# A change to a kernel

A Trainium2 kernel in raw Bass. Each change is traced through the code before it is run; then its result is given, and at the end why.

## The inputs

From the reference program:

~~~python
D_MODEL = 1024
BATCH = 1
SEQ = 1024
DEPTH = 1
DEC_BATCH = 1
DEC_SEQ = 32
PAST_LEN = 1024
CHUNK = 64
HA = 8
DKA = 128
DVA = 128
CONV_W = 4
QK_A = HA * DKA
VA = HA * DVA
C_CONV = 2 * QK_A + VA
HB = 8
DHB = 64
WB = HB * DHB
BAND_CHUNKS = 8
BAND_PAST = BAND_CHUNKS * CHUNK
REL_MIN = -(CHUNK - 1)
REL_MAX = 128
N_REL = REL_MAX - REL_MIN + 1
O_Z = C_CONV
O_B = O_Z + VA
O_A = O_B + HA
O_QKV_B = O_A + HA
O_GATE = O_QKV_B + 3 * WB
N_IN = O_GATE + 2 * D_MODEL
N_GROUPS = 4
EXP_PER_GROUP = 4
N_EXPERTS = N_GROUPS * EXP_PER_GROUP
D_EXPERT = 256
TOP_K = 2
ALPHA = (2 * DEPTH) ** 0.25
BETA_INIT = (8 * DEPTH) ** -0.25
LN_EPS = 1e-5
RMS_EPS = 1e-6
kernel_name = 'hybrid_streaming_encoder_step'
~~~

The reference program's inputs, by name, type and shape:

~~~text
x_prompt: float32 [1, 1024, 1024]
x_sample: float32 [1, 32, 1024]
c_prompt: float32 [1, 1024]
c_sample: float32 [1, 1024]
state_conv_a: float32 [1, 1, 3, 3072]
state_gdn: float32 [1, 1, 8, 128, 128]
cache_k_b: float32 [1, 1, 512, 8, 64]
cache_v_b: float32 [1, 1, 512, 8, 64]
ln_in_g: float32 [1024]
ln_in_b: float32 [1024]
w_mod: float32 [1, 1024, 6144]
b_mod: float32 [1, 6144]
w_in: float32 [1, 1024, 7696]
conv_w: float32 [1, 4, 3072]
a_log: float32 [1, 8]
dt_bias: float32 [1, 8]
gdn_norm_w: float32 [1, 128]
rel_bias: float32 [1, 8, 192]
w_up_a: float32 [1, 1024, 1024]
w_up_b: float32 [1, 512, 1024]
w_out: float32 [1, 1024, 1024]
ln1_g: float32 [1, 1024]
ln1_b: float32 [1, 1024]
w_rg: float32 [1, 1024, 4]
b_rg: float32 [1, 4]
w_re: float32 [1, 1024, 16]
b_re: float32 [1, 16]
w_gate_e: float32 [1, 16, 1024, 256]
w_up_e: float32 [1, 16, 1024, 256]
w_down_e: float32 [1, 16, 256, 1024]
ln2_g: float32 [1, 1024]
ln2_b: float32 [1, 1024]
~~~

## The kernel

This version passes the check below. Parts that the changes do not touch are left out, as marked.

~~~python
from contextlib import ExitStack
import numpy as np
import concourse.bass as bass
from concourse import mybir
F32 = mybir.dt.float32
F32R = mybir.dt.float32r
ALU = mybir.AluOpType
ACT = mybir.ActivationFunctionType
AX = mybir.AxisListType
P = 128
D = 1024
KD = D // P
PR = 1024
SR = 32
ROWS = PR + SR
TILES = PR // P + 1
PAD = TILES * P
NJ = 3
NW = ROWS // NJ
PIN = PR - 2 * NW
HA = 8
CH = 64
# ... lines 23 to 29 left out
PAIRS = HB // 2
BAND = 512
KT = BAND // P + 1
# ... lines 33 to 37 left out
MAXCH = 32
TCH = MAXCH + 4
RING = 4
TAB_E, TAB_S, TAB_END, TAB_N = 0, TCH, 2 * TCH, 2 * TCH + NE
# ... lines 42 to 68 left out
        self.nc, self.ctx, self.d = nc, ctx, dram
# ... lines 70 to 86 left out
def sb(nc, ctx, name, shape, dtype=F32):
    return ctx.enter_context(nc.sbuf_tensor(name, shape, dtype))
def plain(ap):
    return ap.bitcast(F32)
def split_matmul(pe, out, lhsT, rhs, start, stop):
    (lh, ll), (rh, rl) = lhsT, rhs
    pe.matmul(out, lh, rh, start=start, stop=False)
    pe.matmul(out, lh, rl, start=False, stop=False)
    return pe.matmul(out, ll, rh, start=False, stop=stop)
# ... lines 96 to 101 left out
def phase_entry(nc, c):
    d = c.d
    COLS = 512
# ... lines 105 to 107 left out
    TAB, FIRST, W = d["table"].shape[1], P - CH, KT * P
# ... lines 109 to 111 left out
    with ExitStack() as ctx:
# ... lines 113 to 118 left out
        mod = [sb(nc, ctx, f"mod{i}", [P, COLS]) for i in range(2)]
# ... lines 120 to 141 left out
        stat_done, std_done, xn, turned, xT_in, hx_done, sx_done, last_done, hi_done, hi_v, lo_done = (
            c.sem("n_" + n) for n in ("stat", "std", "xn", "turned", "xTin", "hx", "sx", "last", "hi", "hiv", "lo"))
# ... lines 144 to 146 left out
        with nc.Block() as block:
            @block.sync
            def _(sp):
# ... lines 150 to 177 left out
                for lo, hi in ((C_ID + 1, C_M16), (C_M16 + 1, NCONST)):
                    sp.dma_start(c.consts[:, lo:hi, :], d["consts"][:, lo:hi, :]).then_inc(rest_in, 16)
                sp.wait_ge(tab_out, 16)
                for h in range(HB):
                    row = d["table"][h, 0:W]
                    sp.dma_start(d["toeplitz"][h], bass.AP(row.tensor, row.offset, [[1, P], [1, W]])).then_inc(c.toep, 16)
                sp.wait_ge(rest_in, 32)
            @block.scalar
            def _(act):
# ... lines 187 to 198 left out
                def weights(w):
                    act.wait_ge(g_raw, 16 * (w + 1))
                    act.activation(c.w2[w][0][:, :, :], c.wraw[:, :, :], ACT.Copy).then_inc(g_high, 1)
                def modulation(q):
# ... lines 203 to 205 left out
                    act.activation(mod[q % 2][:, :], psm[:, :], ACT.Copy).then_inc(m_taken, 1)
# ... lines 207 to 242 left out
                for n in range(NJ):
                    act.wait_ge(b_ready, n + 1)
                    act.activation(rT[:, n * NW:(n + 1) * NW], pb[n], ACT.Copy).then_inc(b_taken, 1)
# ... lines 246 to 337 left out
            def _(dve):
# ... lines 339 to 379 left out
                def weights(w):
                    dve.wait_ge(g_high, w + 1)
                    hi, lo = c.w2[w]
                    dve.tensor_tensor(lo[:, :, :], c.wraw[:, :, :], plain(hi[:, :, :]), ALU.subtract).then_inc(g_split, 1)
                def low(k):
# ... lines 385 to 388 left out
                    hi, lo = (m[:, k, :] for m in c.hT)
                    dve.tensor_tensor(lo, xT[:, k, :], plain(hi), ALU.subtract).then_inc(lo_done, 1)
                dve.wait_ge(tab_in, 16)
                end = FIRST + NREL
                for lo, hi, src in ((0, FIRST, tab[:, 0:1].to_broadcast([HB, FIRST])), (FIRST, end, tab[:, :]),
                                    (end, TAB, tab[:, NREL - 1:NREL].to_broadcast([HB, TAB - end]))):
                    dve.tensor_scalar(tab8[:, lo:hi], src, INV, None, ALU.mult).then_inc(tab_made, 1)
# ... lines 396 to 433 left out
def phase_deltanet(nc, c):
# ... lines 435 to 444 left out
    QB, KB, VB, ZB = range(4)
# ... lines 446 to 466 left out
    def slot_steps(h, n):
        per = 4 if h == HA - 1 else 6 if h in (-1, HA - 2) else 8
        total = start(h + 1) - start(h)
        lo, hi = (min(per * i, 3 * i + 6 if h == HA - 1 else total, total) for i in (n, n + 1))
# ... lines 471 to 480 left out
    use, count = {}, [0] * NGRP
# ... lines 482 to 491 left out
    with ExitStack() as ctx:
# ... lines 493 to 495 left out
        wraw, w2 = c.wraw, c.w2
# ... lines 497 to 521 left out
        S = [buf(f"S{i}", [P, P]) for i in range(2)]
# ... lines 523 to 531 left out
        bank = [c.banks[:, i, :] for i in range(8)]
        pj, stg, ob, sw = (bank[0], bank[6]), bank[1:4], bank[4:6], bank[7]
# ... lines 534 to 570 left out
        with nc.Block() as block:
            @block.sync
            def _(sp):
                for dst, src in ((cw, d["conv_w"]), (cst, d["conv_state"])):
                    sp.dma_start(dst[:, :, :, :], src).then_inc(s["small"], 16)
# ... lines 576 to 594 left out
                for h in range(-1, HA):
# ... lines 596 to 608 left out
                    if h == HA - 1:
                        sp.wait_ge(s["pj_taken"], 2 + NJ * (jobs.index((h, VB)) + 1))
# ... lines 611 to 616 left out
                    sp.dma_start(d["ya"][h], yat[:, 0:ROWS]).then_inc(c.ya_out, 16)
# ... lines 618 to 620 left out
            def _(act):
                def high(w):
# ... lines 623 to 625 left out
                    if w > 2:
                        act.wait_ge(s["pj_ready"], NJ * (w - 2))
                    act.activation(w2[w % 2][0][:, :, :], wraw[:, :, :], ACT.Copy).then_inc(s["w_high"], 1)
                def take(i):
                    (h, b), j = jobs[i // NJ], i % NJ
                    if i >= NJ:
                        act.wait_ge(s["pj_ready"], i + 1 - NJ)
# ... lines 633 to 637 left out
                    else:
# ... lines 639 to 642 left out
                        elif j < 2:
                            x = act.activation(raw[b][:, CW - 1 + j * NW:CW - 1 + (j + 1) * NW], src[:, 0:NW], ACT.Copy)
                        else:
                            act.activation(raw[b][:, SOFF - CW + 1:SOFF], cst[:, h, b, :], ACT.Copy)
                            act.activation(raw[b][:, SOFF:SOFF + SR], src[:, PIN:NW], ACT.Copy)
                            act.activation(c.tail[:, h, b, 0:3], src[:, PIN - 3:PIN], ACT.Copy)
                            act.activation(c.tail[:, h, b, 3:6], src[:, NW - 3:NW], ACT.Copy)
                            x = act.activation(raw[b][:, CW - 1 + 2 * NW:CW - 1 + PR], src[:, 0:PIN], ACT.Copy)
                    x.then_inc(s["pj_taken"], 1)
                    if j == NJ - 1:
                        high(i // NJ + 2)
                def tap(a, b):
                    act.wait_ge(s["pj_taken"], 2 + NJ * (jobs.index((a, b)) + 1))
                    if a > 0:
                        last = "T_V" if b == VB else "QK"
                        act.wait_ge(full[NGRP - 1], use[a - 1, last, NGRP - 1] + 1)
# ... lines 659 to 662 left out
                def silu(a, b):
                    act.wait_ge(s[f"conv{b}"], a + 1)
                    act.activation(f[b][:, 0:PR], f[b][:, 0:PR], ACT.Silu)
                    act.activation(f[b][:, PR:ROWS], f[b][:, SCONV:SCONV + SR], ACT.Silu).then_inc(s["actv"], 1)
# ... lines 667 to 669 left out
                def prep(a):
                    if a > 0:
                        tap(a, QB)
                    yield
                    silu(a, KB)
                    yield
                    act.wait_ge(s["dm_min"], a + 1)
                    act.activation(Dm[:, :], Dm[:, :], ACT.Exp).then_inc(s["dm"], 1)
                    yield
# ... lines 679 to 685 left out
                    yield
                    silu(a, QB)
                    square(a)
                    yield
# ... lines 690 to 693 left out
                    yield
                    yield
# ... lines 696 to 698 left out
                    yield
# ... lines 700 to 708 left out
                def evacuate_upper(a, stage, dst):
                    up = HALVES[0]
                    for g in range(NGRP):
                        src = take_from(act, a, stage, g)
                        act.activation(dst(g), src[up, 0:G3 * HB2].rearrange("p (t n) -> p t n", n=HB2),
# ... lines 714 to 783 left out
            def _(pool):
                def low(w):
# ... lines 786 to 788 left out
                    hi, lo = w2[w % 2]
                    pool.tensor_tensor(lo[:, :, :], wraw[:, :, :], plain(hi[:, :, :]), ALU.subtract).then_inc(s["w_split"], 1)
# ... lines 791 to 810 left out
            def _(pe):
                def products(ws):
                    for w in ws:
                        if w >= EARLY:
                            weights_split(pe, w)
                        for j in range(NJ):
                            i = NJ * w + j
                            pe.wait_ge(s["pj_taken"], NJ + 1 if i == NJ + 1 else i + 1)
                            for k in range(KD):
                                mm = split_matmul(pe, pj[i % 2][:, 0:NW], [m[:, k, :] for m in w2[w % 2]],
                                                  c.h(k, j * NW, (j + 1) * NW), start=(k == 0), stop=(k == KD - 1))
                                if k == KD - 1:
                                    mm.then_inc(s["pj_ready"], 1)
                                yield
# ... lines 825 to 861 left out
                def prep(a):
                    yield
                    yield
                    pe.wait_ge(s["actv"], 3 * a + 1)
                    stage(a, "KK", mul(f[KB], f[KB]))
                    yield
                    yield
                    yield
                    norms(a)
                    yield
                    stage(a, "T_K", turn(f[KB]))
                    yield
# ... lines 874 to 964 left out
            def _(dve):
# ... lines 966 to 988 left out
                def low(w):
                    dve.wait_ge(s["w_high"], w - EARLY + 1)
                    hi, lo = w2[w % 2]
                    dve.tensor_tensor(lo[:, :, :], wraw[:, :, :], plain(hi[:, :, :]), ALU.subtract).then_inc(s["w_split_v"], 1)
# ... lines 993 to 997 left out
                def prep(a):
# ... lines 999 to 1001 left out
                    yield
                    tap(a, KB, 3)
                    yield
# ... lines 1005 to 1009 left out
                    yield
                    tap(a, QB, 1)
                    yield
                    tap(a, QB, 2)
                    tap(a, QB, 3)
                    yield
                    low(first_job[a - 1] + 1)
                    yield
# ... lines 1018 to 1021 left out
                    yield
# ... lines 1023 to 1027 left out
                    yield
# ... lines 1029 to 1038 left out
                    yield
# ... lines 1040 to 1042 left out
                    yield
# ... lines 1044 to 1053 left out
                    yield
                    for j in range(5, 8):
                        eliminate(j)
                    yield
# ... lines 1058 to 1062 left out
                    yield
# ... lines 1064 to 1066 left out
                    yield
# ... lines 1068 to 1071 left out
                    yield
# ... lines 1073 to 1075 left out
                    yield
                    tap(a, VB, 2)
                    tap(a, VB, 3)
                def combine(a, stage, dst, other, op):
                    for g in range(NGRP):
                        src = take_from(dve, a, stage, g)
                        dve.tensor_tensor(grp(dst, g), src[:, 0:W3], grp(other, g), op).then_inc(free[g], 1)
                def rows_scaled(a, g):
                    return c1[:, G3 * g:G3 * g + G3].unsqueeze(2).to_broadcast([P, G3, HB2])
                def plus_rt(a, stage, dst):
                    for g in range(NGRP):
                        src = take_from(dve, a, stage, g)
                        dve.tensor_tensor(dst(g), src[:, 0:G3 * HB2], hgrp(RT, g), ALU.add).then_inc(free[g], 1)
# ... lines 1089 to 1132 left out
                def output(h, name):
# ... lines 1134 to 1142 left out
                    if name == "T_O":
                        if h > 0:
                            dve.wait_ge(c.ya_out, 16 * h)
                        dve.wait_ge(s["pj_taken"], 2 + NJ * (jobs.index((h, ZB)) + 1))
                        for g in range(NGRP):
                            src = take_from(dve, h, "T_O", g)
                            lo, hi = g * W3, min((g + 1) * W3, ROWS)
                            dve.scalar_tensor_tensor(out=yat[:, lo:hi], in0=src[:, 0:hi - lo], scalar=nw[:, 0:1],
                                                     in1=zs[:, lo:hi], op0=ALU.mult, op1=ALU.mult).then_inc(free[g], 1)
# ... lines 1152 to 1188 left out
                for i, sem in enumerate((s["pj_taken"], s["o_taken"])):
                    dve.memset(ssq[:, 1, i:i + 1], 0.0).then_inc(sem, 2)
                for b in range(3):
                    st.mark(dve.memset(raw[b][:, 0:CW - 1], 0.0))
                    st.mark(dve.memset(f[b][:, ROWS:PAD], 0.0))
# ... lines 1194 to 1210 left out
                            dve.tensor_copy(S[1][:, :], sw[:, P:2 * P]).then_inc(s["S"], 1)
# ... lines 1212 to 1237 left out
def phase_attention(nc, c):
    d = c.d
    W = KT * P
    NKS = BAND + SR
    SCALE = float(DHB) ** -0.5
    ORDER = (2, 0, 1)
    FILL = 2
    with ExitStack() as ctx:
        def buf(name, shape, dtype=F32):
            return sb(nc, ctx, name, shape, dtype)
        yb = [buf(f"yb{i}", [P, ROWS]) for i in range(2)]
        w = [buf(f"wa{i}", [P, KD, P]) for i in range(2)] + [c.wraw]
        w2 = [c.w2[1 - c.ahead], [buf(f"wa1_{n}", [P, KD, P], F32R) for n in ("high", "low")], c.w2[c.ahead]]
        qT = [c.raw[0], buf("qT1", [P, PAD])]
        kT = [c.raw[1], buf("kT1", [P, ROWS])]
        vT = c.raw[2]
        v = [buf(f"v{i}", [P, TILES, P]) for i in range(2)]
        kc, vc = buf("kc", [P, BAND]), buf("vc", [P, BAND // P, P])
        bias, brev = buf("bias", [P, 2, W]), buf("brev", [P, 2, W])
        x = [buf(f"sx{i}", [P, W]) for i in range(2)]
        pr = [[buf(f"pr{i}{j}", [P, W]) for j in range(2)] for i in range(2)]
        pt = [buf(f"pt{i}", [P, W]) for i in range(2)]
        waits, warm = buf("waits", [P, 1]), buf("exp_warm", [P, 1])
# ... lines 1261 to 1270 stand in the diff
            "pt_taken", "y_ready", "y_taken", "chain", "qz", "bm_in", "bm_zero", "g_in", "g_high", "g_split", "g_ready", "m_step",
            "m_taken", "rows_out", "l1_rows", "part")}
# ... lines 1273 to 1279 stand in the diff
        wm_in = [c.sem(f"a_wm{i}") for i in range(RM)]
        xt, l0 = spare[0:2], spare[2:4]
        x_in, x0_out = ([c.sem(f"a_{n}{i}") for i in range(2)] for n in ("xin", "x0out"))
        l0_in, x_centred, x_made = (c.sem("a_" + n) for n in ("l0", "xcentred", "xmade"))
        STEPS = {1: 2, 2: 1, 3: 2, 4: 1, 5: 2, 6: 1, 7: 2, 8: 1, 9: 2, 10: 2}
        def keys(t):
            if t == TILES - 1:
                return 0, KT, NKS
            first = max(0, t - KT + 1)
            return first, t - first + 1, (t - first + 1) * P
        def bcol(t):
            return 0 if t == TILES - 1 else (KT - keys(t)[1]) * P
        def unit(p, t, e):
            return 2 * (TILES * p + t) + e + 1
# ... lines 1294 to 1297 left out
        def job(p, o, j):
            return 3 * NJ * (p - 1) + NJ * o + j + 1
        with nc.Block() as block:
            @block.sync
            def _(sp):
# ... lines 1303 to 1314 left out
                def cache(p):
                    if p > 0:
                        sp.wait_ge(s["y_ready"], tile(p - 1, TILES - 1))
                    sp.dma_start(kc[:, :], d["k_cache"][p]).then_inc(s["k_in"], 16)
                    sp.dma_start(vc[:, :, :], d["v_cache"][p]).then_inc(s["v_in"], 16)
                def outputs(p):
                    if p > 0:
                        sp.wait_ge(s["pj_taken"], job(p, 2, NJ - 1))
                    sp.wait_ge(s["vt_taken"], NJ * p + NJ)
                    i = p % 2
                    sp.dma_start(d["kb_p"][p], kT[i][:, PR - BAND:PR]).then_inc(s["kv_out"], 16)
                    sp.dma_start(d["kb_s"][p], kT[i][:, PR:ROWS]).then_inc(s["kv_out"], 16)
                    nt = (PR - BAND) // P
# ... lines 1328 to 1341 left out
                def gate_rows(folded):
                    out = d["gate_rows"].rearrange("(g s k) c -> g s (k c)", g=4, s=2)
                    sp.wait_ge(s["part"] if folded else s["m_taken"], 3 if folded else 4)
                    for g, sec in enumerate(ROW_SECTIONS):
                        if (g in (1, 2)) == folded:
                            for n in (2 * sec, 2 * sec + 1):
                                m, lo = n // 4, n % 4 * 32
                                sp.dma_start(out[g][:, n % 2 * 512:n % 2 * 512 + 512], mod[lo:lo + 2, m - 1, :]).then_inc(s["rows_out"], 16)
# ... lines 1350 to 1355 left out
                for j in range(4):
                    sp.dma_start(mod[32 * j:32 * j + 2, :, :], rows[j, 1:3].unsqueeze(0).to_broadcast([2, 2, 512])).then_inc(s["bm_in"], 16)
                for p in range(PAIRS):
                    if p == PAIRS - 1:
                        sp.wait_ge(s["sc_ready"], tile(p - 1, TILES - 1))
# ... lines 1361 to 1395 left out
            def _(act):
                def high(p, o):
# ... lines 1398 to 1401 left out
                    if p > 1:
                        act.wait_ge(s["pj_ready"], job(p - 1, o, NJ - 1))
                    act.activation(w2[b][0][:, :, :], w[b][:, :, :], ACT.Copy).then_inc(s["w_high"], 1)
                def take(p, o, j):
                    act.wait_ge(s["pj_ready"], job(p, o, j))
                    dst = (qT[p % 2], kT[p % 2], vT)[ORDER[o]]
                    if ORDER[o] == 2:
                        act.wait_ge(s["vt_ready"], NJ * p)
                    if ORDER[o] == 0 and p >= 2:
                        act.wait_ge(s["sc_ready"], tile(p - 2, TILES - 1))
# ... lines 1412 to 1418 stand in the diff
                        act.wait_ge(s["y_ready"], tile(p - 2, TILES - 1))
                        act.wait_ge(s["kv_out"], 64 * (p - 1))
                    dst, src = v[p % 2], v_bank[p][j].rearrange("p (t n) -> p t n", n=P)
                    if j < NJ - 1:
                        a = act.activation(dst[:, NJ * j:NJ * j + NJ, :], src, ACT.Copy)
                    else:
                        act.activation(dst[0:SR, TILES - 1, :], src[0:SR, 2, :], ACT.Copy)
                        a = act.activation(dst[:, NJ * j:NJ * j + 2, :], src[:, 0:2, :], ACT.Copy)
                    a.then_inc(s["vt_taken"], 1)
                def soft(p, t, e):
                    nk = keys(t)[2]
                    act.wait_ge(s["x_ready"], unit(p, t, e))
                    if tile(p, t) > 2:
                        act.wait_ge(s["pt_ready"], unit(p, t, e) - 4)
                    act.activation(pr[tile(p, t) % 2][e][:, 0:nk], x[e][:, 0:nk], ACT.Exp, scale=SCALE, bias=num[:, e, 1:2],
                                   accum_out=num[:, e, 2:3]).then_inc(s["p_ready"], 1)
                def turned(p, t, e):
                    n = keys(t)[1]
                    act.wait_ge(s["pt_ready"], unit(p, t, e))
# ... lines 1438 to 1441 left out
                    else:
                        act.activation(pt[e][0:SR, BAND:W], pst[0:SR, BAND:W], ACT.Copy)
                        a = act.activation(pt[e][:, 0:BAND], pst[:, 0:BAND], ACT.Copy)
# ... lines 1445 to 1448 left out
                for p in range(PAIRS):
                    for i in range(TILES + 2):
                        if p == PAIRS - 1 and i in GATE_AT:
                            g = GATE_AT.index(i)
                            act.wait_ge(s["g_in"], 16 * g + 16)
                            act.wait_ge(s["pj_ready"], job(p, g, NJ - 1))
                            act.activation(c.w2[c.ahead ^ g][0][:, :, :], c.wraw[:, :, :], ACT.Copy).then_inc(s["g_high"], 1)
# ... lines 1456 to 1469 left out
                for n in range(NJ):
                    act.wait_ge(s["g_ready"], n + 1)
                    act.activation(c.first_gate[:, n * NW:(n + 1) * NW], gate_bank[n][:, 0:NW], ACT.Copy)
            @block.gpsimd
            def _(pool):
# ... lines 1475 to 1482 left out
                    pool.dma_start(m[:, :], row.partition_broadcast(P)).then_inc(l0_in, 16)
                load(0)
                for t in range(TILES):
                    if t + 1 < TILES:
                        load(t + 1)
                    pool.wait_ge(x_made, t + 1)
# ... lines 1489 to 1503 stand in the diff
                        yield
# ... lines 1505 to 1511 stand in the diff
                    if j > 0 and p > 0:
                        pe.wait_ge(s["vt_taken"], NJ * p + j)
                    for t in range(NJ * j, NJ * j + NJ):
                        r = rows_of(t)
                        tr = pe.transpose(v_bank[p][j][0:r, (t - NJ * j) * P:(t - NJ * j + 1) * P],
                                          vT[:, t * P:t * P + r], c.consts[:, C_ID, :])
                    tr.then_inc(s["vt_ready"], 1)
                def scores(p, t):
                    if t == 0 and p == 0:
                        pe.wait_ge(s["qz"], 1)
                    elif t == 0:
                        pe.wait_ge(s["pj_taken"], job(p, 2, NJ - 1))
                    if t > 0 or p > 0:
                        pe.wait_ge(s["x_ready"], unit(p, t, 0) - 1)
# ... lines 1526 to 1539 stand in the diff
                    n = keys(t)[1]
                    pe.wait_ge(s["p_norm"], unit(p, t, e))
                    if unit(p, t, e) > 1:
                        pe.wait_ge(s["pt_taken"], unit(p, t, e) - 1)
                    else:
                        pe.wait_ge(s["vt_taken"], NJ)
                    for k in range(n):
                        m = SR if t == TILES - 1 and k == n - 1 else P
                        tr = pe.transpose(pst[0:m, k * P:(k + 1) * P], pr[tile(p, t) % 2][e][:, k * P:k * P + m], c.consts[:, C_ID, :])
                    tr.then_inc(s["pt_ready"], 1)
                def values(p, t, vjobs):
                    first, n, _ = keys(t)
                    pe.wait_ge(s["pt_taken"], unit(p, t, 1))
                    if t > 0 or p > 0:
                        pe.wait_ge(s["y_taken"], tile(p, t) - 1)
                    pe.wait_ge(s["vt_taken"], vjobs)
# ... lines 1556 to 1570 left out
                def modulation():
                    pe.wait_ge(s["pj_taken"], job(PAIRS - 1, 2, NJ - 1))
                    for i in range(MSTEPS):
                        k = i % KD
                        for half in range(2):
                            n = 2 * i + half
                            pe.wait_ge(wm_in[n % RM], 16 * (n // RM + 1))
# ... lines 1578 to 1591 stand in the diff
                            if k == KD - 1:
                                mm.then_inc(s["g_ready"], 1)
                            yield
                gate = gates()
                def gate_steps(count):
                    for _ in range(count):
                        next(gate, None)
                for p in range(PAIRS):
# ... lines 1600 to 1603 left out
                    for i in range(TILES + 2):
                        if i < TILES:
                            scores(p, i)
                        vjob = p + 1 < PAIRS and NJ <= i < 2 * NJ
                        if vjob:
                            pe.wait_ge(s["y_taken"], tile(p, i - 3))
                            turn_v(p + 1, i - NJ)
                        last = p == PAIRS - 1
                        step(0 if last else FILL)
                        if i >= 2:
                            values(p, i - 2, NJ * (p + 1) + (i - NJ + 1 if vjob else NJ if p + 1 < PAIRS and i >= 2 * NJ else 0))
# ... lines 1615 to 1625 stand in the diff
                        if last and i == TILES:
                            gate_steps(2)
                gate_steps(NJ * KD)
            @block.vector
            def _(dve):
                PER = 4 + 4 * TILES
                dve.memset(mod[:, :, :], 0.0).then_inc(s["bm_zero"], 1)
                dve.memset(qT[0][:, ROWS:PAD], 0.0)
                dve.memset(qT[1][:, ROWS:PAD], 0.0).then_inc(s["qz"], 1)
                def soft(st, p, t, e):
                    nk, b0 = keys(t)[2], bcol(t)
                    if unit(p, t, e) > 2:
                        dve.wait_ge(s["p_ready"], unit(p, t, e) - 2)
                    dve.wait_ge(s["sc_ready"], tile(p, t))
                    dve.memset(waits[:, :], 0.0)
                    st.link(dve.tensor_tensor_reduce(x[e][:, 0:nk], sc[e][:, 0:nk], bias[:, e, b0:b0 + nk],
                                                     1.0, -3.0e38, ALU.add, ALU.max, num[:, e, 0:1]))
                    dve.tensor_scalar(num[:, e, 1:2], num[:, e, 0:1], -SCALE, None, ALU.mult).then_inc(s["x_ready"], 1)
                def norm(st, p, t, e):
                    nk = keys(t)[2]
                    dve.wait_ge(s["p_ready"], unit(p, t, e))
                    st.link(dve.reciprocal(num[:, e, 3:4], num[:, e, 2:3]))
                    pn = pr[tile(p, t) % 2][e][:, 0:nk]
                    dve.tensor_scalar(pn, pn, num[:, e, 3:4], None, ALU.mult).then_inc(s["p_norm"], 1)
# ... lines 1650 to 1666 left out
                    dve.wait_ge(x_centred, t + 1)
                    dve.scalar_tensor_tensor(out=rows[0:r, :], in0=rows[0:r, :], scalar=c.rstd0[0:r, t:t + 1], in1=l0[1][0:r, :],
                                             op0=ALU.mult, op1=ALU.add).then_inc(x_made, 1)
                def take_mod(m):
                    if m == 0:
                        dve.wait_ge(s["bm_in"], 64)
# ... lines 1673 to 1679 stand in the diff
                    dve.wait_ge(s["l1_rows"], 64)
                    dve.wait_ge(s["m_taken"], 4)
                    dve.tensor_tensor(brev[64:P, 0, 0:512], offset, scale, ALU.mult).then_inc(s["part"], 1)
                    dve.wait_ge(s["part"], 1)
                    dve.tensor_tensor(shift, shift, brev[64:P, 0, 0:512], ALU.add).then_inc(s["part"], 1)
                    dve.tensor_tensor(scale, scale, gain, ALU.mult).then_inc(s["part"], 1)
                def low(p, o):
                    b = ORDER[o]
                    dve.wait_ge(s["w_high"], split(p, o))
                    if p > 1:
                        dve.wait_ge(s["pj_ready"], job(p - 1, o, NJ - 1))
                    dve.tensor_tensor(w2[b][1][:, :, :], w[b][:, :, :], plain(w2[b][0][:, :, :]),
                                      ALU.subtract).then_inc(s["w_split"], 1)
                st = Chain(dve, s["chain"])
                def turned_bias(p):
# ... lines 1695 to 1699 left out
                    for e in range(2):
                        st.mark(dve.memset(bias[CH:P, e, 0:CH], -1e30))
                        st.mark(dve.memset(bias[0:CH, e, W - CH:W], -1e30))
                    st.wait()
                turned_bias(0)
                for p in range(PAIRS):
                    for i in range(TILES + 2):
# ... lines 1707 to 1710 left out
                        if p == PAIRS - 1 and i in GATE_AT:
                            g = GATE_AT.index(i)
                            hi, lo = c.w2[c.ahead ^ g]
                            dve.wait_ge(s["g_high"], g + 1)
                            dve.wait_ge(s["pj_ready"], job(p, g, NJ - 1))
                            dve.tensor_tensor(lo[:, :, :], c.wraw[:, :, :], plain(hi[:, :, :]), ALU.subtract).then_inc(s["g_split"], 1)
# ... lines 1717 to 1734 left out
def phase_merge(nc, c):
# ... lines 1736 to 1743 left out
    with ExitStack() as ctx:
        raw = [c.wraw, sb(nc, ctx, "wx1", [P, KD, P])]
        w2 = [c.w2[c.ahead], c.w2[1 - c.ahead]]
        yraw = [sb(nc, ctx, f"y_raw{i}", [P, ROWS]) for i in range(RAW_Y)]
        yb2 = [nc.alloc_sbuf_tensor_at(f"yb_{n}", [P, PAIRS, ROWS], F32R, offset=c.wo_at + i * PAIRS * ROWS * 4)
               for i, n in enumerate(("high", "low"))]
        gate = [c.mixT, sb(nc, ctx, "gate_b", [P, KD, ROWS])]
        psg = [ctx.enter_context(nc.psum_tensor(f"pg{i}", [P, 512], F32)) for i in range(RG)]
        psu = [ctx.enter_context(nc.psum_tensor(f"pu{i}", [P, 512], F32)) for i in range(RU)]
# ... lines 1753 to 1764 left out
        def cols(n):
            return slice(n * NW, (n + 1) * NW)
# ... lines 1767 to 1773 left out
        with nc.Block() as block:
# ... lines 1775 to 1802 left out
            def _(pe):
                def product(j, lead, out, rhs):
                    for n in range(NJ):
                        for k in range(depth(j)):
                            if n == 0 and j > 1 and k in (0, depth(j) // 2):
                                pe.wait_ge(w_split, 2 * (j - 2) + 1 + k // (depth(j) // 2))
                            if n == 0 and j in lead:
                                pe.wait_ge(y_split, lead[j] + k + 1)
                            if k == 0:
                                yield n
                            mm = split_matmul(pe, out(n)[:, 0:NW], [m[:, k, :] for m in w2[j % 2]], rhs(k, n),
                                              start=(k == 0), stop=(k == depth(j) - 1))
                        yield mm
                for j in range(1, B0):
                    step = product(j, {}, lambda n: psg[(NJ * j + n) % RG], lambda k, n: c.h(k, n * NW, (n + 1) * NW))
# ... lines 1818 to 1821 left out
                for j in range(B0, JOBS):
                    ys = yb2 if j < A0 else c.hT
                    first = NJ * (j - B0)
                    step = product(j, {B0: 0, A0: PAIRS}, lambda n: psu[(first + n) % RU], lambda k, n: [m[:, k, cols(n)] for m in ys])
# ... lines 1826 to 1835 left out
            def _(act):
                def high(j):
                    free(act, j - 2)
                    for h in range(2):
                        act.wait_ge(w_in[j % 2][h], 16 * (j // 2))
                        act.activation(w2[j % 2][0][:, half(j, h), :], raw[j % 2][:, half(j, h), :], ACT.Copy).then_inc(w_high, 1)
                act.activation(gate[0][:, 0, :], c.first_gate[:, :], ACT.Sigmoid).then_inc(g_taken, NJ)
                for j in range(JOBS):
                    if 0 < j < B0:
                        for n in range(NJ):
                            act.wait_ge(g_ready, NJ * (j - 1) + n + 1)
                            act.activation(gate[j % 2][:, j // 2, cols(n)], psg[(NJ * j + n) % RG][:, 0:NW], ACT.Sigmoid).then_inc(g_taken, 1)
# ... lines 1848 to 1853 left out
            def _(dve):
                def low(j):
                    free(dve, j - 2)
                    hi, lo = w2[j % 2]
                    for h in range(2):
                        dve.wait_ge(w_high, 2 * (j - 2) + h + 1)
                        dve.tensor_tensor(lo[:, half(j, h), :], raw[j % 2][:, half(j, h), :], plain(hi[:, half(j, h), :]),
                                          ALU.subtract).then_inc(w_split, 1)
                for j in range(JOBS):
                    if j == B0:
                        dve.wait_ge(g_taken, NJ * B0)
                    if j >= B0:
                        q = 1 if j < A0 else 0
                        row = (j - B0) % KD
                        for n in range(NJ):
                            use, g = NJ * (j - B0) + n, gate[q][:, row, cols(n)]
                            dve.wait_ge(u_ready, use + 1)
                            dve.tensor_tensor(g, psu[use % RU][:, 0:NW], g, ALU.mult).then_inc(u_taken, 1)
# ... lines 1872 to 1876 left out
                    for i in y_after(j):
                        hi, lo = y_parts(i)
                        dve.wait_ge(y_high, i + 1)
                        dve.tensor_tensor(lo, yraw[i % RAW_Y][:, :], plain(hi), ALU.subtract).then_inc(y_split, 1)
                dve.wait_ge(mixed, NJ * KD)
def phase_residual(nc, c):
# ... lines 1883 to 1888 left out
    with ExitStack() as ctx:
# ... lines 1890 to 1906 left out
        psy = [ctx.enter_context(nc.psum_tensor(f"py{i}", [P, 1024], F32)) for i in range(2)]
        pst = ctx.enter_context(nc.psum_tensor("pt_x1", [P, KD, P], F32))
        psr = ctx.enter_context(nc.psum_tensor("p_rt", [P, 512], F32))
        psg = ctx.enter_context(nc.psum_tensor("p_g", [P, 512], F32))
# ... lines 1911 to 1921 left out
        with nc.Block() as block:
            @block.sync
            def _(sp):
# ... lines 1925 to 1940 left out
                for i in range(TILES + 1):
# ... lines 1942 to 1944 left out
                    if i >= 1:
                        u = i - 1
                        for ready, dst, src, out in ((h2_ready, d["h2"], h2, h_out), (x1_ready, d["x1"], x1, x_out)):
                            sp.wait_ge(ready, i)
                            sp.dma_start(dst[place(u), :], src[u % 2][0:rows_at(u), :]).then_inc(out[u % 2], 16)
# ... lines 1950 to 1953 left out
            def _(pe):
                def sample():
                    pe.wait_ge(c.wo_in, 16 * KD // 2)
                    for k in range(KD):
                        for q in range(4):
                            mm = pe.matmul(flat2(pst[:, :, :])[q * GRP:(q + 1) * GRP, 0:QW], c.mixT[:, k, PR:ROWS],
# ... lines 1960 to 1990 left out
                for i in range(1, TILES):
# ... lines 1992 to 1994 left out
                    def product(k, h):
                        return split_matmul(pe, psy[i % 2][:, h * 512:(h + 1) * 512], [m[:, k, :] for m in mix2[i % 2]],
                                            [w[:, k, h * 512:(h + 1) * 512] for w in wo2], start=(k == 0), stop=(k == KD - 1))
                    if i == 1:
                        for k in range(KD):
                            pe.wait_ge(wo_low, k + 1)
                            for h in range(2):
                                mm = product(k, h)
                        mm.then_inc(y_ready, 2)
                    else:
                        for h in range(2):
                            for k in range(KD):
                                mm = product(k, h)
# ... lines 2008 to 2156 left out
def dispatch(nc, c, psc, pso, pse):
# ... lines 2158 to 2232 left out
    def route(dve, tabled, routed):
# ... lines 2234 to 2277 left out
        for i, k in enumerate((1, 2, 4, 8)):
            dst = end[i % 2]
            st.mark(dve.tensor_copy(dst[:, 0:k], src[:, 0:k]))
            st.link(dve.tensor_tensor(dst[:, k:NE], src[:, k:NE], src[:, 0:NE - k], ALU.add))
            src = dst
# ... lines 2283 to 2310 left out
        for at in (TAB_E, TAB_S):
# ... lines 2312 to 2330 left out
def phase_experts(nc, c):
# ... lines 2332 to 2334 left out
    with ExitStack() as ctx:
# ... lines 2336 to 2400 left out
        with nc.Block() as block:
            @block.sync
            def _(sp):
# ... lines 2404 to 2420 left out
                with sp.Fori(1, NE // RING) as m:
                    for e in range(RING):
                        last = sp.value_load(c.table[0:1, bass.ds(RING * m + (e - RING + TAB_END), 1)], min_val=0, max_val=MAXCH)
                        sp.wait_ge(dn, last + 2)
# ... lines 2425 to 2432 left out
                for dst, src in ((c.lng2, d["ln2_g"]), (c.lnb2, d["ln2_b"])):
                    sp.dma_start(dst[:, :], src.partition_broadcast(P)).then_inc(c.ln_in, 16)
# ... lines 2435 to 2662 left out
    same, blk = r // P == col // P, r // 16 == col // 16
# ... lines 2664 to 2726 left out
def build(nc, d):
    with ExitStack() as ctx:
# ... lines 2729 to 2731 left out
        c.one = sb(nc, ctx, "one", [P, 1])
# ... lines 2733 to 2736 left out
        c.table = ctx.enter_context(nc.sbuf_tensor("table", [1, NTAB], mybir.dt.int32))
        c.mv0, c.rstd0 = sb(nc, ctx, "mv0", [P, TILES, 2]), sb(nc, ctx, "rstd0", [P, TILES])
        c.ya_out = ctx.enter_context(nc.semaphore("ya_out"))
        c.toep = ctx.enter_context(nc.semaphore("toep"))
        with ExitStack() as mixers, ExitStack() as inputs:
# ... lines 2742 to 2745 left out
            with ExitStack() as part, ExitStack() as mid:
# ... lines 2747 to 2749 left out
                with ExitStack() as first:
# ... lines 2751 to 2753 left out
                    c.raw = [mid.enter_context(nc.sbuf_tensor(f"raw{i}", [P, PAD if i == 0 else RAW], F32, side="right"))
# ... lines 2755 to 2759 left out
            mixers.enter_context(nc.sbuf_tensor("wo_room", [P, 2 * PAIRS, ROWS], F32, side="right"))
            c.wo_at = nc.sbuf_top
            c.wo = nc.alloc_sbuf_tensor_at("wo_raw", [P, KD, D], F32, offset=c.wo_at)
            c.wo_in = ctx.enter_context(nc.semaphore("wo_in"))
# ... lines 2764 to 2767 left out
        c.ln_in = ctx.enter_context(nc.semaphore("l2_in"))
        with ExitStack() as part:
# ... lines 2770 to 2772 left out
            c.w_in = [ctx.enter_context(nc.semaphore(f"w_in{i}")) for i in range(RING)]
# ... lines 2774 to 2776 left out
            c.g_in = [ctx.enter_context(nc.semaphore(f"g_in{i}")) for i in range(2)]
            c.idx_ready, c.pool_done = (ctx.enter_context(nc.semaphore(n)) for n in ("idx_ready", "pool_done"))
# ... lines 2779 to 2800 left out
~~~

## The check

Each version is built for the chip and then run in the instruction-level simulator with its race detector on. The run must end, and the outputs must be finite and agree with the reference within bounds. A version can fail by a data race, a semaphore race, a deadlock, NaN or inf, wrong values, a read of memory that it has not written, or a refusal by the build. The simulator fills memory that was never written with NaN and refuses most reads of bytes that still belong to an earlier tile. The race detector takes semaphore waits and drains, with what follows from them, as order. Queue order serves between TensorE's matmuls and transposes, except in the row-tile case below; on another engine it does not order a compute instruction's write after an earlier compute instruction's read, whatever the distance. It also counts as data races, when nothing orders them, two engines on one PSUM bank and 32-partition quadrant, reads included; two matmuls from different row tiles of one tiling mode into one bank and quadrant; and two Pool instructions in which different Q7 cores both read or both write the same 16 partitions, the cores being counted from each operand's start partition. A wait on an engine's compute instruction covers its earlier compute instructions. Most reads of SBUF or PSUM bytes last written under another tensor's name are refused, padding included.

## Change 1, to the kernel above

~~~diff
--- before.py
+++ after.py
@@ -1261,10 +1261,11 @@
         num = buf("num", [P, 2, 4])
         mod = buf("mod2", [P, 2, 512])
         spare = [buf(f"spare{i}", [P, D]) for i in range(4)]
-        sc = [ctx.enter_context(nc.psum_tensor(f"sc{i}", [P, 1024], F32)) for i in range(2)]
+        score = ctx.enter_context(nc.psum_tensor("scores", [P, 3 * 512], F32))
+        sc = [score[:, 0:W], score[:, 3 * 512 - W:3 * 512]]
         pst = ctx.enter_context(nc.psum_tensor("pst", [P, 1024], F32))
         psy = ctx.enter_context(nc.psum_tensor("psy", [P, 512], F32))
-        pj = ctx.enter_context(nc.psum_tensor("pja", [P, 512], F32))
+        pj = [ctx.enter_context(nc.psum_tensor(f"pja{i}", [P, 512], F32)) for i in range(2)]
         s = {n: c.sem("a_" + n) for n in (
             "w0", "w1", "w2", "w_high", "w_split", "bias_in", "bias", "k_in", "v_in", "yb_out", "kv_out",
             "pj_ready", "pj_taken", "vt_ready", "vt_taken", "sc_ready", "x_ready", "p_ready", "p_norm", "pt_ready",
@@ -1273,7 +1274,7 @@
         early = [flat2(w[b][:, :, :]) for b in range(2)] + [spare[i][:, :] for i in range(4)]
         ring = early + [m[:, 0:D] for m in (qT[0], kT[0], flat2(v[0][:, :, :]))]
         v_bank = [[psy[:, 0:NJ * P], pst[:, 0:NJ * P], pst[:, 512:512 + NJ * P]]] + [[psy[:, 0:NJ * P]] * NJ] * (PAIRS - 1)
-        gate_bank = [sc[0][:, 0:512], sc[0][:, 512:1024], sc[1][:, 0:512]]
+        gate_bank = [pj[1], score[:, 0:512], score[:, 2 * 512:3 * 512]]
         GATE_AT = (2, TILES + 1)
         c.first_gate = nc.alloc_sbuf_tensor_at("gate_first", [P, ROWS], F32, offset=c.vT_at)
         RM, MSTEPS = len(ring), 2 * KD
@@ -1412,7 +1413,7 @@
                     if ORDER[o] == 1 and p >= 2:
                         act.wait_ge(s["sc_ready"], tile(p - 2, TILES - 1))
                         act.wait_ge(s["kv_out"], 64 * (p - 1))
-                    act.activation(dst[:, j * NW:(j + 1) * NW], pj[:, 0:NW], ACT.Copy).then_inc(s["pj_taken"], 1)
+                    act.activation(dst[:, j * NW:(j + 1) * NW], pj[job(p, o, j) % 2][:, 0:NW], ACT.Copy).then_inc(s["pj_taken"], 1)
                 def take_v(p, j):
                     act.wait_ge(s["vt_ready"], NJ * p + j + 1)
                     if p >= 2:
@@ -1489,15 +1490,15 @@
                     pool.dma_start(d["x0"][place(t), :], xt[t % 2][0:rows_of(t), :]).then_inc(x0_out[t % 2], 16)
             @block.tensor
             def _(pe):
-                def product(p, o, j, out):
+                def product(p, o, j):
                     b = ORDER[o]
                     if j == 0 and (p > 1 or o > 0):
                         pe.wait_ge(s["w_split"], split(p, o))
                     n = job(p, o, j)
-                    if n > 1:
-                        pe.wait_ge(s["pj_taken"], n - 1)
+                    if n > 2:
+                        pe.wait_ge(s["pj_taken"], n - 2)
                     for k in range(KD):
-                        mm = split_matmul(pe, out[:, 0:NW], [m[:, k, :] for m in w2[b]],
+                        mm = split_matmul(pe, pj[n % 2][:, 0:NW], [m[:, k, :] for m in w2[b]],
                                           c.h(k, j * NW, (j + 1) * NW), start=(k == 0), stop=(k == KD - 1))
                         if k == KD - 1:
                             mm.then_inc(s["pj_ready"], 1)
@@ -1505,7 +1506,7 @@
                 def products(p):
                     for o in range(3):
                         for j in range(NJ):
-                            yield from product(p, o, j, pj)
+                            yield from product(p, o, j)
                 def turn_v(p, j):
                     if j == 0 and p > 0:
                         pe.wait_ge(s["pj_taken"], job(p, 0, NJ - 1))
@@ -1526,14 +1527,16 @@
                     first, n, nk = keys(t)
                     if t == TILES - 1:
                         pe.wait_ge(s["k_in"], 16 * p + 16)
-                    cuts = [(0, min(nk, BAND))] + ([(BAND, nk)] if nk > BAND else [])
-                    for a, b in cuts:
-                        for e in range(2):
+                    parts = [(0, 0, min(nk, BAND)), (1, min(nk, P), min(nk, BAND)), (0, min(nk, BAND), nk), (1, 0, min(nk, P)), (1, min(nk, BAND), nk)]
+                    if t < TILES - 1:
+                        parts = parts[0:1] + [(1, min(nk, P), nk)] + parts[2:4]
+                    for e, a, b in parts:
+                        if a < b:
                             lo, hi = e * DHB, e * DHB + DHB
                             if t < TILES - 1:
                                 rhs = kT[p % 2][lo:hi, first * P + a:first * P + b]
                             else:
-                                rhs = kc[lo:hi, :] if a == 0 else kT[p % 2][lo:hi, PR:ROWS]
+                                rhs = kc[lo:hi, a:b] if a < BAND else kT[p % 2][lo:hi, PR:ROWS]
                             mm = pe.matmul(sc[e][:, a:b], qT[p % 2][lo:hi, t * P:(t + 1) * P], rhs, start=True, stop=True)
                     mm.then_inc(s["sc_ready"], 1)
                 def turn(p, t, e):
@@ -1578,14 +1581,15 @@
                         if i == KD:
                             pe.wait_ge(s["m_taken"], 2)
                         for j in range(4):
-                            mm = pe.matmul(pj[32 * j:32 * j + 32, :], c.sc[:, k, :],
+                            mm = pe.matmul(pj[0][32 * j:32 * j + 32, :], c.sc[:, k, :],
                                            ring[(2 * i + j // 2) % RM][:, j % 2 * 512:j % 2 * 512 + 512], start=(k == 0), stop=(k == KD - 1))
                         mm.then_inc(s["m_step"], 1)
                         yield
                 def gates():
-                    pe.wait_ge(s["x_ready"], unit(PAIRS - 1, TILES - 1, 1))
                     pe.wait_ge(s["g_split"], 1)
                     for n in range(NJ):
+                        if n == 1:
+                            pe.wait_ge(s["x_ready"], unit(PAIRS - 1, TILES - 1, 1))
                         for k in range(KD):
                             mm = split_matmul(pe, gate_bank[n][:, 0:NW], [m[:, k, :] for m in c.w2[c.ahead]],
                                               c.h(k, n * NW, (n + 1) * NW), start=(k == 0), stop=(k == KD - 1))
@@ -1615,11 +1619,15 @@
                         step(min(1, STEPS.get(i, 0)) if last else FILL)
                         if last and i >= TILES:
                             gate_steps(1)
+                        if last and 4 <= i < TILES:
+                            gate_steps(1)
                         if 1 <= i <= TILES:
                             turn(p, i - 1, 0)
                         step(max(0, STEPS.get(i, 0) - 1) if last else FILL)
                         if last and i == TILES:
                             gate_steps(2)
+                        if last and 4 <= i < TILES:
+                            gate_steps(1)
                         if 1 <= i <= TILES:
                             turn(p, i - 1, 1)
                         step(0 if last else FILL)
@@ -1673,7 +1681,7 @@
                     dve.wait_ge(s["m_step"], KD * (m + 1))
                     for h in range(2):
                         lo, sec = 64 * h, 2 * (m + 1) + h
-                        dve.scalar_tensor_tensor(out=mod[lo:lo + 64, m, :], in0=pj[lo:lo + 64, :], scalar=1.0 if sec in (2, 4, 5) else 0.0,
+                        dve.scalar_tensor_tensor(out=mod[lo:lo + 64, m, :], in0=pj[0][lo:lo + 64, :], scalar=1.0 if sec in (2, 4, 5) else 0.0,
                                                  in1=mod[lo:lo + 64, m, :], op0=ALU.add, op1=ALU.add).then_inc(s["m_taken"], 1)
                 def fold():
                     scale, shift, gain, offset = mod[0:64, 1, :], mod[64:P, 0, :], brev[0:64, 0, 0:512], brev[0:64, 1, 0:512]
~~~

### Trace

1. The diff, hunk by hunk.
- Hunk 1: the two `sc` tensors of 1024 columns become views of one `score` tensor of 1536 columns. `pj` becomes two tensors.
- Hunk 2: `gate_bank` becomes `pj[1]`, `score[:, 0:512]`, `score[:, 1024:1536]`.
- Hunk 3: ScalarE `take` reads `pj[job % 2]`.
- Hunks 4 and 5: `product` writes `pj[n % 2]` and waits for `pj_taken >= n - 2`.
- Hunk 6: `scores` issues its matmuls from a `parts` list. `kc` is sliced `a:b`.
- Hunk 7: `modulation` writes `pj[0]`. The `x_ready` wait in `gates` moves to `n == 1`.
- Hunk 8: two more `gate_steps(1)` per trip for `4 <= i < TILES` in the last pair.
- Hunk 9: `take_mod` reads `pj[0]`.

2. Constants and PSUM space. `KT = 512 // 128 + 1 = 5`, `W = 640`, `TILES = 9`, `NW = 352`, `NKS = 544`, `DHB = 64`, `PAIRS = 4`. Banks before: 2 + 2 + 2 + 1 + 1 = 8. Banks after: `score` 3, `pst` 2, `psy` 1, `pja0` 1, `pja1` 1, again 8. Every tensor is a whole number of 2 KiB banks, so the total fits.

3. Layout of `score`. Call its banks A (columns 0 to 511), B (512 to 1023) and C (1024 to 1535).
- `sc[0]` is columns 0 to 639: keys 0:512 in A, keys 512:640 in B at 512 to 639.
- `sc[1]` starts at 1536 - 640 = 896: keys 0:128 in B at 896 to 1023, keys 128:640 in C.
The bytes of the two views are disjoint, but bank B is now shared by `e = 0` and `e = 1`.

4. Does any matmul output cross a bank? For `t < 8` the list is `(0, 0, min(nk,512))`, `(1, min(nk,128), nk)`, `(0, min(nk,512), nk)`, `(1, 0, min(nk,128))`.
- `t = 0`, `nk = 128`: e0 0:128 into A, two empty parts, e1 0:128 into B.
- `t = 3`, `nk = 512`: e0 0:512 into A, e1 128:512 into C, an empty part, e1 0:128 into B.
- `t = 4` to 7, `nk = 640`: e0 0:512 into A, e1 128:640 into C (512 columns, exactly the bank), e0 512:640 into B, e1 0:128 into B.
- `t = 8`, `nk = 544`: e0 0:512 A, e1 128:512 C, e0 512:544 B, e1 0:128 B, e1 512:544 C.
Each output lies in one bank, and columns `0:nk` are written for both heads. At `t = 8`, `a < BAND` selects `kc[lo:hi, a:b]` for `a` = 0 and 128, and `kT[...][lo:hi, PR:ROWS]`, 32 columns, for `a = 512`. The shapes agree.

5. Do the `start=True` flags spoil a neighbour in B? The Trainium skill, "PSUM — Partial Sum Buffer", states that the first-matmul flag clears written-bits over the bank and leaves the data. Every score matmul has `start=True, stop=True` and overwrites its own columns, so no partial sum exists to lose.

6. Which row tiles write bank B? The operands are `qT[p % 2][lo:hi, ...]` and `kT[p % 2][lo:hi, ...]` with `lo, hi = e * DHB, e * DHB + DHB`. So e0 uses SBUF partitions 0:64 and e1 uses 64:128. The Trainium skill, "TensorE: Matmul & The Clock Gate", states that the row of the tile position is the start partition of the operands, and that small-K matmuls in distinct row groups run concurrently. The two heads are therefore different row tiles of one tiling mode, K = 64 with 128 output partitions. Before the change e0 wrote only `sc0` and e1 only `sc1`, so the two row tiles never met in a bank.

7. Are the two writers of B ordered? At `p = 0`, `t = 4`, part three writes `score` columns 512 to 639 from row tile 0. Part four writes columns 896 to 1023 from row tile 64. Both cover partitions 0:128, so all four quadrants of B. The loop body between them holds no wait and no drain. The only increment is `mm.then_inc(s["sc_ready"], 1)` after the loop. The check denies queue order across row tiles and counts two such matmuls into one bank and quadrant as a data race, and the PSUM page already cited says disjoint columns do not help. This conflict is certain on every schedule.

8. Could it arise before `t = 4`? For `t` = 0 to 3 only e1 writes B, and successive tiles are separated by `pe.wait_ge(s["x_ready"], unit(p, t, 0) - 1)`. That value is `unit(p, t - 1, 1)`, raised after both VectorE reads of the previous tile, and those reads follow `sc_ready`. The same wait keeps TensorE writes away from the reads in `tensor_tensor_reduce` of `sc[e][:, 0:nk]`. Both readers are on VectorE, so sharing B brings in no second engine. Tiles 0 to 3 are clean, and tile 4 of pair 0 is the first conflict.

9. Double-buffered projection. Job 1 writes `pj[1]` and job 2 writes `pj[0]`, both without a `pj_taken` wait. Job 3 writes `pj[1]` after `pj_taken >= 1`, which is the read of job 1. `take` waits `pj_ready >= job(p, o, j)` and reads the same parity. The last job is `9 * 2 + 6 + 2 + 1 = 27`, in `pj[1]`, after `pj_taken >= 25`. The new waits are weaker than the old ones, so they add no cycle, and `turn_v` and `scores` keep their own `pj_taken` waits on `vT`, `qT` and `kT`.

10. Modulation and gate. `modulation` waits `pj_taken >= 27` before writing `pj[0]`, which covers the read of job 26. `take_mod` reads `pj[0]` after `m_step`. Gate chunk 0 writes `pj[1]` from `i = 4`. Is the read of job 27 finished? With `STEPS[1] = 2`, `step` runs at `i = 1`, and if it drives `modulation` its wait on 27 precedes the gate. The binding of `step` is in lines 1600 to 1603, which are left out. The `g_split >= 1` wait is met by the VectorE split at `i = GATE_AT[0] = 2`.

11. Gate step count. The new calls give 2 steps for each of `i` = 4 to 8, ten in all, if both lines run. Chunk 0 has `KD = 8` steps, used up at `i = 7`. The ninth step comes at `i = 8` and enters `n == 1`, waiting `x_ready >= unit(3, 8, 1) = 72`. `scores(3, 8)` is already issued at that point, but `turn(3, 7, 0)` is not. VectorE `soft` for unit 72 needs `p_ready >= 70`, and ScalarE `soft` for unit 70 needs `pt_ready >= 66`, issued in earlier trips. Whether VectorE or ScalarE first wait on a later TensorE step depends on loop bodies that are left out. A hang here would fall in the last pair, far after step 7. The same wait orders the gate writes into A and C after the last score reads.

12. Weighing. Space, shapes and bank bounds close in steps 2 and 4, and the projection ring closes in step 9. Step 7 gives a conflict that needs no unlucky timing: `(0, 512, 640)` and `(1, 0, 128)` follow each other on TensorE from row tiles 0 and 64 into bank B at `p = 0`, `t = 4`. The open points of steps 10 and 11 are only possible and lie in pair 3. The run is expected to stop with a data race reported as a PSUM bank conflict in `scores`.

Verdict before the run: it fails with a data race (chance of passing: 6 in 100).

### Result

The version failed with a data race.

~~~text
PsumBankConflict: PSUM bank conflict (core 0): PE WRITE(scores) and the earlier PE WRITE(scores) both use PSUM bank 1, partitions 0-31, and nothing orders them: the earlier instruction is PE instruction #4459 and engine PE is only synchronized with PE instructions through #4441. PSUM collision: two Tensor Engine matmuls from different row tiles (stationary operands at SBUF partitions 0 and 64, tiling mode 64x128) write the same PSUM bank quadrant (partitions 0-127 and 0-127) without ordering. The PE array runs different row tiles of one tiling mode concurrently; on trn2 this is NRT error 1004 (PSUM_COLLISION) at 4 or more fp32 columns per matmul and silently wrong sums at 1-2 columns.
Prior Instruction I-10230 :  PE Matmult out=[dt.float32@scores_set+512:[[1536, 128], [1, 128]]] in=[dt.float32@raw1_set+512:[[1062, 64], [1, 128]], dt.float32@raw0_set+512:[[1152, 64], [1, 128]]] start_tensor_calc=True stop_tensor_calc=True tile_size=(64, 128) tile_position=(0, 0) 
Current Instruction I-10231 :  PE Matmult out=[dt.float32@scores_set+896:[[1536, 128], [1, 128]]] in=[dt.float32@raw1_set+67968:[[1062, 64], [1, 128]], dt.float32@raw0_set+74240:[[1152, 64], [1, 128]]] start_tensor_calc=True stop_tensor_calc=True tile_size=(64, 128) tile_position=(64, 0)  update:S[a_sc_ready]++1
~~~

## Trying a fix

Step 7 found this fault: prior I-10230 writes score columns from 512 at tile position (0, 0), current I-10231 writes from 896 at (64, 0), both in bank 1. A completion wait between the heads' bank writes is missing; the tile's sc_ready increment comes only on I-10231.

~~~diff
--- before.py
+++ after.py
@@ -1271,5 +1271,5 @@
             "pj_ready", "pj_taken", "vt_ready", "vt_taken", "sc_ready", "x_ready", "p_ready", "p_norm", "pt_ready",
             "pt_taken", "y_ready", "y_taken", "chain", "qz", "bm_in", "bm_zero", "g_in", "g_high", "g_split", "g_ready", "m_step",
-            "m_taken", "rows_out", "l1_rows", "part")}
+            "m_taken", "rows_out", "l1_rows", "part", "sc_head")}
         early = [flat2(w[b][:, :, :]) for b in range(2)] + [spare[i][:, :] for i in range(4)]
         ring = early + [m[:, 0:D] for m in (qT[0], kT[0], flat2(v[0][:, :, :]))]
@@ -1533,4 +1533,6 @@
                     for e, a, b in parts:
                         if a < b:
+                            if e == 1 and a == 0:
+                                pe.wait_ge(s["sc_head"], tile(p, t))
                             lo, hi = e * DHB, e * DHB + DHB
                             if t < TILES - 1:
@@ -1539,4 +1541,6 @@
                                 rhs = kc[lo:hi, a:b] if a < BAND else kT[p % 2][lo:hi, PR:ROWS]
                             mm = pe.matmul(sc[e][:, a:b], qT[p % 2][lo:hi, t * P:(t + 1) * P], rhs, start=True, stop=True)
+                            if e == 0 and b == nk:
+                                mm.then_inc(s["sc_head"], 1)
                     mm.then_inc(s["sc_ready"], 1)
                 def turn(p, t, e):
~~~

Head 0 raises sc_head exactly once per tile, on the part ending at nk; head 1 waits for that count before its part at a = 0, including the last tile. Later increments follow the wait on TensorE. Consecutive tiles already have the x_ready wait. The wait needs only an earlier matmul, so it cannot close a cycle. One more semaphore and the earlier gate wait, whose surrounding lines are partly left out, remain risks; neither looks large. Chance of passing: 84 in 100.

The patched version passed the check.

The run confirms that the wait removes the reported conflict and that no other fault stops the check; the patched version was not run on a chip. It cures the fault: on every tile head 1's part at `a = 0` starts after head 0's last part has completed. The definition of `tile` is left out; this reading takes it to count the tiles from 1, as the printed waits on `sc_ready`, which rises once per tile, suggest. On tiles 0 to 3 of a pair head 0 does not write the shared bank, so the wait there gives up an overlap for nothing. Limiting wait and increment to `nk > BAND`, with the count adjusted, would be enough.

## Why change 1 failed

The check's rule decides the case: two matmuls from different row tiles of one tiling mode may not write one bank and quadrant without order, and queue order does not serve between them. Before the change the heads were just as unordered, but each `sc` tensor had its own banks.

A chip would be harmed too: the Trainium skill, "PSUM — Partial Sum Buffer", reports error 1004 for such writes at four or more fp32 columns, and these have 128.

The trace in hindsight. Steps 6 and 7 decided it, and they hold: the run stopped at the two matmuls that step 7 names.

The doubt of step 10 can be settled from printed lines. `scores(3, 0)` runs at `i = 0` and waits `pe.wait_ge(s["pj_taken"], job(p, 2, NJ - 1))`, which is 27. So the read of job 27 is finished before gate chunk 0 writes `pj[1]` at `i = 4`, whatever `step` is bound to.

Step 11 rested on left-out loop bodies of VectorE and ScalarE, and the failing run stopped before pair 3. The patched version keeps the same gate steps and the `n == 1` wait, and its run ended without a hang or race, which settles that doubt for the simulator's check.

To carry over. When PSUM views are repacked so that two outputs share a bank, list every matmul that writes that bank and compare the start partitions of their operands. Writers from different row tiles of one tiling mode that also share a 32-partition quadrant of the bank need a wait on a completion semaphore, or a drain, between them, even at disjoint columns and back to back on TensorE.
